# A change to a kernel

A Trainium2 kernel in raw Bass. Each change is traced through the code before it is run; then its result is given, and at the end why.

## The inputs

From the reference program:

~~~python
D_MODEL = 2048
BATCH = 1
SEQ = 256
DEPTH = 1
N_DIFF_HEADS = 8
DIFF_QK_DIM = 64
DIFF_V_DIM = 2 * DIFF_QK_DIM
N_DSA_HEADS = 8
DSA_HEAD_DIM = 128
N_IDX_HEADS = 16
IDX_DIM = 64
INDEX_TOPK = 256
D_FF = ((8 * D_MODEL // 3 + 255) // 256) * 256
ROPE_THETA = 500000.0
ROPE_FRACTION = 4
Q_BLOCK = 128
ADA_CHUNKS = 6
RMS_EPS = 1e-6
DIFF_Q = N_DIFF_HEADS * 2 * DIFF_QK_DIM
DIFF_K = N_DIFF_HEADS * 2 * DIFF_QK_DIM
DIFF_V = N_DIFF_HEADS * DIFF_V_DIM
DSA_Q = N_DSA_HEADS * DSA_HEAD_DIM
DSA_K = DSA_HEAD_DIM
DSA_V = DSA_HEAD_DIM
IDX_Q = N_IDX_HEADS * IDX_DIM
IDX_K = IDX_DIM
IDX_W = N_IDX_HEADS
PROJ_SIZES = (DIFF_Q, DIFF_K, DIFF_V, DSA_Q, DSA_K, DSA_V, IDX_Q, IDX_K, IDX_W)
PROJ_TOTAL = sum(PROJ_SIZES)
MIX_WIDTH = DIFF_V + N_DSA_HEADS * DSA_HEAD_DIM
GRID_W = 64
N_META = 16
EPS = 1e-6
NEG_INF = -1e30
NA_HEADS = 8
NA_HEAD_DIM = 128
NA_WIN_ROWS = 8
NA_WIN_COLS = 16
NA_COL_BLOCK = 16
NA_KEY_COLS = NA_COL_BLOCK + NA_WIN_COLS
MLA_HEADS = 8
MLA_Q_RANK = 512
def setup_inputs(seed=0):
    out = dict(first_inputs(seed))
    for name, value in second_inputs(seed + 1).items():
        if name != "x":
            out[name + "_2"] = value
    return out
def setup_inputs(seed=0):
    import zlib
    import numpy as np
    out = dict(_drawn_inputs(seed))
    spreads = {}
    factors = {'g_ffn_post': 3.429,
     'lambda_q1': 8.0,
     'na_q_g_2': 3.783,
     'na_k_g_2': 3.006,
     'na_meta_bias_2': 11.905,
     'mla_cq_g_2': 4.405,
     'mla_q_g_2': 4.319,
     'mla_k_g_2': 4.763,
     'conv_b_2': 30.433,
     'na_rpb_2': 5.655,
     'na_out_g_2': 2.758,
     'mla_out_g_2': 2.79,
     'ffn_norm_g_2': 4.083}
    for name, (base, spread) in spreads.items():
        noise = np.random.default_rng([zlib.crc32(name.encode()), seed]).standard_normal(out[name].shape)
        drawn = base * np.exp(spread * noise) if base else spread * noise
        out[name] = __import__('jax').numpy.asarray(drawn.astype(out[name].dtype))
    for name, factor in factors.items():
        out[name] = (out[name] * factor).astype(out[name].dtype)
    return out
~~~

## The kernel

This version passes the check below. Parts that the changes do not touch are left out, as marked.

~~~python
import math
from collections import deque
from contextlib import ExitStack
import numpy as np
import concourse.bass as bass
from concourse import mybir
P = 128
F32 = mybir.dt.float32
F32R = mybir.dt.float32r
I32 = mybir.dt.int32
ALU = mybir.AluOpType
ACT = mybir.ActivationFunctionType
AX_X = mybir.AxisListType.X
T = 256
D = 2048
KD = D // P
FF = 5632
NM = 16
L = T + NM
NQ2 = T + 2
MASKED = -1.0e30
TAKEN = -3.0e38
EPS = 1e-6
LAM_INIT = 0.8 - 0.6 * math.exp(0.0)
SLOTS = 9
CHUNK_K = 2
# ... lines 27 to 32 left out
S_BANKS, S_BANK, T_BANK, O_BANK, M_BANK = (3, 4), 4, 5, 6, 7
# ... lines 34 to 47 left out
NCON1 = 6 * P
CON2, NCON2 = {}, 0
# ... lines 50 to 55 left out
    for lo, hi in pairs:
# ... lines 57 to 59 left out
def shape_constants():
# ... lines 61 to 89 left out
    cols = np.where((kc[None] >= start[:, None]) & (kc[None] < start[:, None] + 16), 0.0, MASKED).astype(np.float32)
# ... lines 91 to 96 left out
class Queues:
# ... lines 98 to 112 left out
    def pe(self, fn, after=(), sig=None):
        return self.put("tensor", fn, after, sig, 1)
    def act(self, fn, after=(), sig=None):
        return self.put("scalar", fn, after, sig, 1)
    def dve(self, fn, after=(), sig=None):
        return self.put("vector", fn, after, sig, 1)
    def pool(self, fn, after=(), sig=None):
        return self.put("gpsimd", fn, after, sig, 1)
    def dma(self, out, src, after=(), sig=None):
        return self.put("sync", lambda e: e.dma_start(out, src), after, sig, 16)
# ... lines 123 to 141 left out
    def __init__(self, w, kts, cols, tiles, moving, n, evac, before=None, native=False, later=None, gap=2):
        self.w, self.kts, self.cols, self.tiles = w, kts, cols, tiles
        self.moving, self.n, self.evac, self.before = moving, n, evac, before
        self.native, self.later, self.gap = native, later, gap
def size(shape):
    n = 4
    for s in shape[1:]:
        n *= s
    return (n + 31) // 32 * 32
def build(nc, io, out_dram):
    with ExitStack() as ctx:
        q = Queues(nc, ctx)
        pe, act, dve, pool, dma = q.pe, q.act, q.dve, q.pool, q.dma
        BASE, BYTES = 16512, 212800
        ctx.enter_context(nc.sbuf_tensor("arena", [P, BYTES // 4], F32))
        class Region:
            def __init__(self, off):
                self.off = off
            def new(self, name, shape, dt=F32):
                t = nc.alloc_sbuf_tensor_at(name, shape, dt, offset=self.off)
                self.off += size(shape)
                assert self.off <= BASE + BYTES, (name, self.off - BASE - BYTES)
                return t
        def alias(name, off, shape, dt=F32):
            return nc.alloc_sbuf_tensor_at(name, shape, dt, offset=off)
        R = Region(BASE)
        X = R.new("X", [P, KD, NQ2])
        AH = R.new("AH", [P, KD, L], F32R)
# ... lines 170 to 173 left out
        con0 = R.new("con0", [P, 258])
        vec = R.new("vec", [P, NVEC])
        mod = R.new("mod", [P, 96])
        fold = R.new("fold", [P, 96])
        csil = R.new("csil", [P, 16])
        small = R.new("small", [P, 208])
        MB = R.new("MB", [P, 8, NM])
        rsA = R.new("rsA", [P, L])
# ... lines 182 to 189 stand in the diff
        acc = [R.new(f"acc{i}", [P, 2, CHUNK_W]) for i in range(2)]
# ... lines 191 to 197 stand in the diff
        SQR = R.new("SQR", [P, 4, L])
        slot_off = [raw_off + s * CHUNK_B for s in range(SLOTS)] + [BASE + BYTES - CHUNK_B * (s + 1) for s in range(2)] + [sqr_off]
        raw = [alias(f"raw{s}", o, [P, CHUNK_K, CHUNK_W]) for s, o in enumerate(slot_off)]
        whi = [alias(f"whi{s}", o, [P, CHUNK_K, CHUNK_W], F32R) for s, o in enumerate(slot_off)]
        wlo = [alias(f"wlo{s}", o, [P, CHUNK_K, CHUNK_W], F32R) for s, o in enumerate(slot_off)]
        side_off = R.off
        R.off += SIDE
        p_off = R.off
        ident = con0[:, 0:P]
        ones = con0[:, P:2 * P]
        ps = [ctx.enter_context(nc.psum_tensor(f"ps{b}", [P, 512], F32)) for b in range(8)]
        free = [[] for _ in range(8)]
        def v1(name, i=0):
            return vec[:, VEC[name] + i:VEC[name] + i + 1]
        def vn(name, i, n):
            return vec[:, VEC[name] + i:VEC[name] + i + n]
# ... lines 214 to 217 left out
        def mul(o, a, b, after=(), sig="dve_seq"):
            return dve(lambda e: e.tensor_tensor(o, a, b, ALU.mult), after, sig)
        def add(o, a, b, after=(), sig="dve_seq"):
            return dve(lambda e: e.tensor_tensor(o, a, b, ALU.add), after, sig)
        def sub(o, a, b, after=(), sig="dve_seq"):
            return dve(lambda e: e.tensor_tensor(o, a, b, ALU.subtract), after, sig)
        def vcopy(o, a, after=(), sig="dve_seq"):
            return dve(lambda e: e.tensor_copy(o, a), after, sig)
        def zero(o, after=(), sig="dve_seq"):
            return dve(lambda e: e.memset(o, 0.0), after, sig)
        def ts(o, a, s1, op0, s2=None, op1=None, after=(), sig="dve_seq"):
            if s2 is None:
                return dve(lambda e: e.tensor_scalar(o, a, s1, None, op0), after, sig)
            return dve(lambda e: e.tensor_scalar(o, a, s1, s2, op0, op1), after, sig)
        def stt(o, a, s, op0, b, op1, after=(), sig="dve_seq"):
            return dve(lambda e: e.scalar_tensor_tensor(out=o, in0=a, scalar=s, in1=b, op0=op0, op1=op1), after, sig)
        def add_max(o, a, b, mx, after=(), sig="dve_seq"):
            return dve(lambda e: e.tensor_tensor_reduce(out=o, in0=a, in1=b, scale=1.0, scalar=TAKEN, op0=ALU.add,
                                                        op1=ALU.max, accum_out=mx), after, sig)
        def recip(o, a, after=(), sig="dve_seq"):
            return dve(lambda e: e.reciprocal(o, a), after, sig)
        def acopy(o, a, after=(), sig="act_seq", scale=1.0):
            return act(lambda e: e.activation(o, a, ACT.Copy, scale=scale), after, sig)
        def afn(o, a, f, after=(), sig="act_seq", **kw):
            return act(lambda e: e.activation(o, a, f, **kw), after, sig)
        def mm(o, l, r, start=True, stop=True, after=(), sig=None, shared=False):
            return pe(lambda e: e.matmul(o, l, r, start=start, stop=stop, skip_group_check=shared), after, sig)
        def tr(o, a, k=P, after=(), sig=None):
            return pe(lambda e: e.transpose(o, a, con0[0:k, 0:k]), after, sig)
        bias_dram = nc.dram_tensor("na_bias", (8, 2, P, T), F32, kind="Internal").ap()
# ... lines 248 to 264 left out
        def feed_dma(c):
            if c["kind"] == "ada":
                (src, w), = c["src"]
                dst = raw[c["slot"]][:, :, :].rearrange("p k n -> p (k n)").rearrange("p (k n) -> p k n", n=w)
# ... lines 269 to 286 left out
        def feed_los():
            while los:
                c, lo, r, h, t = los.popleft()
# ... lines 290 to 303 left out
        def plan_mm(group, i):
# ... lines 305 to 307 left out
            src, o = [], 0
# ... lines 309 to 323 left out
        def plan_ada(g, k, wide):
            at["ada"] += 1
            rows, cols = (1, 2) if wide else (CHUNK_K, 1)
# ... lines 327 to 329 left out
        tok = {}
# ... lines 331 to 336 left out
        def spawn(gen, lane=None):
            if lane is None:
                lane = turn[0] % 2
                turn[0] += 1
            lanes[lane].append(gen(lane))
# ... lines 342 to 349 left out
        def unit(keys, gen):
            waiting.append((keys, gen))
        def pipe_step(gap):
# ... lines 353 to 357 left out
            if waiting and step["now"] - step["last"] >= gap and all(k in tok for k in waiting[0][0]):
# ... lines 359 to 369 left out
        def drain():
            while any(lanes) or waiting or active:
                assert pump(), "side tasks wait for one another"
        def need(*keys):
            while any(k not in tok for k in keys):
                yield "wait"
        def wait_for(*keys):
            while any(k not in tok for k in keys):
                assert pump(), keys
        def take_m():
            yield
            while True:
                for b in m_banks:
                    if not m_busy[b] and not evac_due[b] and step["quarter"] - m_given[b] >= 2:
                        m_busy[b] = True
                        return b
                yield "wait"
# ... lines 387 to 390 left out
        def give_m(b, *after):
            free[b] = list(after)
            m_busy[b] = False
            m_given[b] = step["quarter"]
# ... lines 395 to 405 left out
        def run_mm(c):
            g = c["group"]
            if c["first"]:
                if g.before:
                    g.before()
                while any(evac_due[bank] for bank, _, _ in g.tiles):
                    assert pump(), "an evacuation waits"
# ... lines 413 to 457 left out
        def run_ada(c, kk):
            g, k, wide = c["g"], c["k0"] + kk, c["wide"]
            n = acc_of(g)
            while k == 0 and acc_due[n]:
                assert pump(), "a sum waits"
# ... lines 463 to 505 left out
        def rsqrt_steps(dst, total, n, bufs, after, sig="rstd", addend=None, m=None, read=None):
# ... lines 507 to 521 left out
        def t3(w):
            return [tmp[:, j, 0:w] for j in range(3)]
        def sum_squares(src_of, ready_of, count, width, step, dst, n, key, also=()):
# ... lines 525 to 555 left out
        OD = alias("OD", p_off, [P, 2, 8, P])
# ... lines 557 to 561 left out
        DV = R1.new("DV", [P, 2, 8, P])
        SQ = R1.new("SQ", [P, 8, T])
        SK = R1.new("SK", [P, T])
        SV = R1.new("SV", [P, 2, P])
        MI = R1.new("MI", [P, T])
# ... lines 567 to 569 left out
        BH = R1.new("BH", [P, 8, T], F32R)
        BL = R1.new("BL", [P, 8, T], F32R)
        VRAW = R1.new("VRAW", [P, 4, T])
# ... lines 573 to 638 left out
            def gen(lane):
                w = wt[lane][0][:, :]
                yield from need("rope1")
                mb = yield from take_m()
                t = mm(ps[mb][:, 0:T], rot, dst, after=[t_raw, t_con1] + free[mb], sig="rot")
                yield
                a = mul(w, ps[mb][:, 0:T], sin, [t, tok["rope1"], tok.get(("wt", lane))])
                give_m(mb, a)
                c = mul(dst, dst, cos, [t])
                tok["wt", lane] = tok[key] = add(dst, dst, w, [a, c], "roped")
# ... lines 649 to 657 left out
            def gen(lane):
                mb = yield from take_m()
                for k in range(2):
                    t = tr(ps[mb][:, k * P:(k + 1) * P], src[:, k * P:(k + 1) * P], after=[t_raw, t_con0] + free[mb],
                           sig="transposed")
                tok["vraw", slot] = t
                tok[key] = acopy(dst, ps[mb][:, 0:2 * P].rearrange("p (k d) -> p k d", k=2), [t], "v_tok")
                give_m(mb, tok[key])
                yield
# ... lines 667 to 828 left out
        DSA_SCALE = float(P) ** -0.5
        def dsa_unit(h, qt):
            def gen(u):
# ... lines 832 to 856 left out
                hi, lo = B2H[:, h, qt * P:(qt + 1) * P], B2L[:, h, qt * P:(qt + 1) * P]
# ... lines 858 to 880 left out
        def w_in_group(c0, evac, native=False):
# ... lines 882 to 952 left out
        for half in range(2):
# ... lines 954 to 981 left out
        def residual_tiles(Y, width, rs, ga, gs, name, key, after):
            t2 = None
            for k in range(KD + 1):
# ... lines 985 to 991 left out
                if k < KD:
                    tok[name, k] = stt(X[:, k, 0:T], y, ga[:, k:k + 1], ALU.mult, X[:, k, 0:T], ALU.add, [t], name)
                    t2 = acopy(AH[:, k, 0:T], X[:, k, 0:T], [tok[name, k]], "m_hi", scale=gs[:, k:k + 1])
                    yield
        def x1_tiles(lane):
            ga, gsf = fold[:, 16:32], fold[:, 32:48]
            ta = mul(ga, mod[:, 32:48], vn("g_attn_post", 0, 16), [tok["mod", g] for g in range(8, 20)])
            tg = stt(gsf, mod[:, 64:80], 1.0, ALU.add, vn("g_ffn_pre", 0, 16), ALU.mult)
            for j in (T, T + 1):
                t = acopy(AH[:, :, j], mod[:, 48:64], [tok["mod", 15]], "m_hi")
# ... lines 1002 to 1007 stand in the diff
        def from_m1(k):
            wait_for(("m1", k))
            return AH[:, k, 0:NQ2], AL[:, k, 0:NQ2], [tok["m1", k]]
        def sc(i):
            return small[:, 176 + i:177 + i]
        def gate_unit1(i, acc_, done, bank):
            t = mul(G[:, i, 0:T], acc_[:, 0:T], rsB[:, 0:T], [done, tok["rs1"], tok.get(("sg", i))])
            u = vcopy(sc(i), acc_[:, T:T + 1], [tok.get(("sg", i))], "gate_t")
# ... lines 1016 to 1033 left out
        def from_act(w, k0):
            def moving(k):
                wait_for(("act", w, k - k0))
# ... lines 1037 to 1040 left out
        def ffn(names, from_gate, n_gate, from_up, n_up, gate_unit, up_unit, evac_down, rstd, first, down, between):
            wg, wu, wd = [tiled(io[n]) for n in names]
            for part, cgs in enumerate((range(0, 6), range(6, 11))):
                k0 = 4 * cgs[0]
                w = (names[1], part)
                for c in cgs:
                    cols = [(512 * c, 512 * c + 512)]
                    plan_group(Group(wg, all_k, cols, full, from_gate, n_gate, gate_unit(c), first if c == 0 else None, later=[rstd]),
                               between and between(part))
                    plan_group(Group(wu, all_k, cols, up_set, from_up, n_up, up_unit(w, 4 * c - k0, w),
                                     (lambda: wait_for(rstd)) if c == 0 else None, later=[rstd]), between and between(part))
# ... lines 1052 to 1069 left out
        def meta_tokens(lane):
            mg = tmp[:, 0, 0:T].rearrange("p (k t) -> p k t", k=KD)
            sq = tmp[:, 1, 0:T].rearrange("p (k t) -> p k t", k=KD)
# ... lines 1073 to 1091 left out
        def some_ada(part):
            def between():
                if at["mm"] % 5 == 0 and len(rest_ada) > 16 * (1 - part):
                    one_ada()
            return between
        ffn1_gu_end = ffn(("w_gate", "w_up", "w_down"), from_m1, NQ2, from_m1, NQ2, lambda c: gate_unit1, up_unit1, evac_down1,
                          "rs1", start_ffn1, [gate_sums, ffn1_down2], some_ada)
        assert not rest_ada
# ... lines 1100 to 1105 stand in the diff
        KN = R3.new("KN", [P, 8, L])
        BNL = alias("BNL", R3.off, [P, 8, NQ2], F32R)
        VB = R3.new("VB", [P, 3, 8, P])
        rc_ = Region(R3.off)
        BMH = R3.new("BMH", [P, 8, NQ2], F32R)
        BML = R3.new("BML", [P, 8, NQ2], F32R)
# ... lines 1112 to 1115 left out
        assert rc_.off <= R3.off
        KA = R3.new("KA", [P, 8, L])
        VA = R3.new("VA", [P, 3, 8, P])
        rc_ = Region(kn_off)
# ... lines 1120 to 1145 stand in the diff
            gf = fold[:, 48:64]
# ... lines 1147 to 1153 stand in the diff
        def from_m2(n):
            def moving(k):
                wait_for(("m2", k))
# ... lines 1157 to 1197 left out
        def head_roots(lane, items, rows, n, dim):
# ... lines 1199 to 1202 left out
            for i in range(0, len(items) + 2, 2):
# ... lines 1204 to 1206 left out
                for k in range(i, min(i + 2, len(items))):
                    src, _, after, squared = items[k]
                    if squared:
                        tiles[k] = (src, after)
                    else:
                        r = b[k % len(b)]
                        tiles[k] = (r, [afn(r, src, ACT.Square, after + [tok.get(("w", lane)), read.get(k - len(b))], "sq")])
                yield
# ... lines 1215 to 1234 stand in the diff
                dst = QN[:, 4 * c + i, :] if c < 2 else QR[:, i, :]
                key = ("qn32", 4 * c + i) if c < 2 else ("qr32", i)
                tok[key] = mul(dst, acc_[:, 0:NQ2], rsA[:, 0:NQ2], [done, tok["rcq"]], "qup")
                if c == 2 and i == 3:
# ... lines 1239 to 1244 stand in the diff
            def evac(i, acc_, done):
                wait_for("rck")
                h = 4 * (c % 2) + i
                if c < 2:
                    wait_for("rcq")
# ... lines 1250 to 1256 stand in the diff
                spawn(tokens2(o, VB, h, ("vb", h), t, h), 1)
                return [t]
            return evac
        def tokens2(src, dst, h, key, t_raw, slot):
            def gen(lane):
                yield from need("zeros")
                mb = yield from take_m()
                b = ps[mb]
                for k in range(2):
                    t = tr(b[:, k * P:(k + 1) * P], src[:, k * P:(k + 1) * P], after=[t_raw] + free[mb], sig="transposed")
                t = tr(b[0:NM, 2 * P:3 * P], src[:, T:L], sig="transposed")
                tok["v2", slot] = t
                if 4 <= slot < 8:
                    tok[["e2", ("s2", 0), ("a2", 0), ("a2", 1)][slot - 4]] = t
                acopy(dst[:, 0:2, h, :], b[:, 0:2 * P].rearrange("p (k d) -> p k d", k=2), [t], None)
                tok[key] = acopy(dst[0:NM, 2, h, :], b[0:NM, 2 * P:3 * P], [tok["zeros"]], "v_tok")
                give_m(mb, tok[key])
                yield
            return gen
        def mla_roots(lane):
            items = [(QN[:, h, :], sel("sel", h, 8), [tok["qn32", h]], False) for h in range(8)]
            for j in range(4):
# ... lines 1279 to 1285 stand in the diff
                y, v = QR[:, j, :], W[lane][0][:, 0:NQ2]
                t = ts(y, y, v1("mla_q_rope_g"), ALU.mult, after=[tok["qr_sq"]], sig="qr_g")
                mb = yield from take_m()
                m = ps[mb][:, 0:NQ2]
                u = mm(m, c2("rot_mla"), y, after=[t] + free[mb], sig="qr_rot")
                yield
                a = mul(v, m, c2("sin", NQ2), [u, tok["w", lane]])
                give_m(mb, a)
                b = mul(y, y, c2("cos", NQ2), [u])
                tok["w", lane] = tok["qr", j] = add(y, y, v, [a, b], "qr")
            return gen
        def mla_keys(lane):
            yield from need("kr")
            items = [(KN[:, h, :], sel("sel", h, 8), [tok["kn32", h]], False) for h in range(8)]
# ... lines 1300 to 1314 stand in the diff
            n = s.shape[-1]
            mx, nm, sm = [st(u, i)[0:rows] for i in range(3)]
            src = S2[u % 2][0:rows, 0:n]
            if bias is None:
                t1 = dve(lambda e: e.tensor_tensor_reduce(out=src, in0=s, in1=ones[0:rows, 0:1].to_broadcast([rows, n]), scale=1.0,
                                                          scalar=TAKEN, op0=ALU.mult, op1=ALU.max, accum_out=mx),
                         [t, tok.get(("s2", u % 2))], "dve_seq")
# ... lines 1322 to 1332 left out
            t2 = tok["s2", u % 2] = afn(E2[0:rows, 0:n], src, ACT.Exp, [t1, tok.get("e2")], "exps", bias=nm,
                                 scale=rq if bias is None else 1.0, accum_out=sm)
            yield
            rc = st(u, 3)[0:rows]
            t = recip(rc, sm, [t2])
            tok["e2"] = ts(A2[u % 2][0:rows, 0:n], E2[0:rows, 0:n], rc, ALU.mult, after=[t, tok.get(("a2", u % 2))], sig="probs")
# ... lines 1339 to 1394 stand in the diff
                mb = yield from take_m()
                m = ps[mb][:, 0:NQ2]
                t = mm(m, ones, SS[:, 0:NQ2], True, True, [tok["sqs"]] + free[mb], "sq_sum")
                yield
                tok[key] = yield from rsqrt_steps(dst, m, 1024, t3(NQ2), [t], m=mb)
            return gen
        def na_keys(c):
            def gen(lane):
                hs = range(4 * c, 4 * c + 4)
                t = yield from head_roots(lane, [(KA[:, h, :], sel("sel", h % 4, 4), [tok["ka32", h]], False) for h in hs], 4, L, P)
                for h in hs:
                    mb = yield from take_m()
                    m = ps[mb][:, 0:L]
                    u = mm(m, ident[0:4, h % 4:h % 4 + 1].to_broadcast([4, P]), W[lane][2][0:4, :], after=[t] + free[mb], sig="root_rows")
                    tok["w", lane] = u
                    yield
                    tok["ka", h] = stt(KA[:, h, :], KA[:, h, :], fold[:, 94:95], ALU.mult, m, ALU.mult, [u, tok["g_na"]], "na_n")
                    give_m(mb, tok["ka", h])
            return gen
        def na_roots(c):
# ... lines 1415 to 1421 stand in the diff
        def evac_ka(c):
            def evac(i, acc_, done):
                h = 4 * c + i
                tok["ka32", h] = mul(KA[:, h, :], acc_[:, 0:L], rsB[:, :], [done], "ka32")
                if i == 3:
                    spawn(na_keys(c), 1 if c else 2)
                return [tok["ka32", h]]
            return evac
# ... lines 1430 to 1441 stand in the diff
            def evac(i, acc_, done):
                h = 4 * c + i
                wait_for(("va", i) if c else ("vb", i))
                t = mul(SQR[:, i, :], acc_[:, 0:L], rsB[:, :], [done, tok["v2", i]], "va32")
                spawn(tokens2(SQR[:, i, :], VA, h, ("va", h), t, i), 1)
# ... lines 1447 to 1449 left out
        def expand_bias():
            for qt in range(2):
                for r in range(2):
                    src = bass.AP(rpb.tensor, (7 - (2 * qt + r)) * 64 + 15, [[960, 8], [-1, 64], [1, T]])
                    dst = bias_dram[:, qt, 64 * r:64 * r + 64, :]
                    tok["bias_dram"] = q.put("gpsimd", lambda e, dst=dst, src=src: e.dma_start(dst, src),
                                             [tok["x1", KD - 1]], "st_bias", 16)
        def na_bias(h):
            i = h % 3
            b = BIAS[i]
            src = bias_dram[h].rearrange("t p k -> p t k")
            t = q.put("gpsimd", lambda e: e.dma_start(b[:, :, 0:T], src),
                      [tok.get(("bias_free", i)), tok["zeros"], tok["bias_dram"]], f"ld_bias{i}", 16)
            for qt in range(2):
                v = b[:, qt, 0:T].rearrange("p (r c) -> p r c", r=4)
# ... lines 1465 to 1490 stand in the diff
        plan_group(Group(w_in2, all_k, [(3584, 3904)], [(0, 0, 0), (1, 128, 0), (2, 192, 0)], from_m2(L), L, evac_ckv, start_b2))
        plan_group(Group(w_in2, all_k, [(3072, 3584)], full, from_m2(NQ2), NQ2, evac_cq))
        def w_in2_group(c0, n, evac):
            plan_group(Group(w_in2, all_k, [(c0, c0 + 512)], full, from_m2(n), n, evac, gap=GAP2))
# ... lines 1495 to 1497 left out
        def kvup_group(c):
            plan_group(Group(w_kvup, list(range(2)), [(512 * c, 512 * c + 512)], full,
                             lambda k: (CKH[:, k, :], CKL[:, k, :], [tok["ck", k]]), L, evac_kvup(c)))
# ... lines 1501 to 1519 stand in the diff
            tok["pad", name] = zero(lo[:, :, T + 1:NQ2].bitcast(F32), [], "cleared")
        def start_out1():
            pad("bm", BMH, BML)
        def start_out2():
            pad("bn", BNH, BNL)
            spawn(sum_squares(lambda k: X[:, k, :], lambda k: [("x3", k)], KD, NQ2, 2, rsA[:, 0:NQ2], D, "rs3"), 1)
        g2 = vn("ffn_norm_g", 0, 16)
# ... lines 1527 to 1533 stand in the diff
                u = add(X[:, n, :], X[:, n, :], o, [t], "x3")
                if half:
                    tok["x3", n] = u
                    u = acopy(AH[:, n, 0:NQ2], X[:, n, :], [u], "m_hi", scale=g2[:, n:n + 1])
                    tok["m3", n] = stt(AL[:, n, 0:NQ2], X[:, n, :], g2[:, n:n + 1], ALU.mult, AH[:, n, 0:NQ2].bitcast(F32),
# ... lines 1539 to 1545 stand in the diff
                plan_group(Group(w_out, ks, [(512 * c, 512 * c + 512)], full, from_mix, NQ2, evac_out(half, c),
                                 [start_out1, start_out2][half] if c == 0 else None))
        def from_m3(n):
            def moving(k):
# ... lines 1550 to 1553 left out
        def start_ffn2():
            wait_for(("x3", KD - 1))
# ... lines 1556 to 1616 left out
def kernel(**inputs):
# ... lines 1618 to 1640 left out
    meta = a["meta_tokens_2"]
# ... lines 1642 to 1660 left out
    arrays, io = {}, {}
    for name, v in host.items():
        v = np.ascontiguousarray(v)
        arrays[f"in_{name}_dram"] = v
        io[name] = nc.dram_tensor(f"in_{name}_dram", v.shape, mybir.dt.from_np(v.dtype), kind="ExternalInput").ap()
# ... lines 1666 to 1669 left out
~~~

## The check

Each version is built for the chip and then run in the instruction-level simulator with its race detector on. The run must end, and the outputs must be finite and agree with the reference within bounds. A version can fail by a data race, a semaphore race, a deadlock, NaN or inf, wrong values, a read of memory that it has not written, or a refusal by the build. The simulator fills memory that was never written with NaN and refuses most reads of bytes that still belong to an earlier tile.

## Change 1, to the kernel above

~~~diff
--- before.py
+++ after.py
@@ -182,8 +182,12 @@
         rsB = R.new("rsB", [P, L])
         con2 = alias("con2", R.off, [P, NCON2])
         RCK = alias("RCK", R.off + size([P, NCON2]), [P, L])
-        KPE2 = alias("KPE2", R.off + size([P, NCON2]) + 4 * L, [P, L])
-        assert size([P, NCON2]) + 8 * L <= 4 * NCON1 + 16 * T
+        rb = Region(R.off + size([P, NCON2]) + 4 * L)
+        KPE2 = rb.new("KPE2", [P, L])
+        QM, QRM = [rb.new(n, [P, 64]) for n in ("QM", "QRM")]
+        PM, PMN = rb.new("PM", [P, 3, 8]), rb.new("PMN", [P, 4])
+        MBR = rb.new("MBR", [P, 2, NM])
+        assert rb.off - R.off <= 4 * NCON1 + 16 * T
         con1 = R.new("con1", [P, NCON1])
         rope1 = R.new("rope1", [P, 4, T])
         acc_off = R.off
@@ -191,7 +195,7 @@
         rb = Region(acc_off)
         BIAS = [rb.new(f"BIAS{i}", [P, 2, L]) for i in range(3)]
         SSA = rb.new("SSA", [P, L])
-        SQS = rb.new("SQS", [P, P + 2])
+        SQS = rb.new("SQS", [P, P])
         assert rb.off <= R.off
         tmp = R.new("tmp", [P, 3, L])
         sqr_off = R.off
@@ -1002,6 +1006,7 @@
                 sub(AL[:, :, j], mod[:, 48:64], AH[:, :, j].bitcast(F32), [t], "m_lo")
             yield from residual_tiles(MIX, T, rsA, ga, gsf, "x1", "m1", [tok["r_mix"], ta, tg])
             tok["ld_meta"] = dma(MT[:, :, :], io["metaT"], [], "ld_meta")
+            dma(MBR[0:4, :, :], io["na_meta_bias"].rearrange("(c h) m -> h c m", c=2), [tok["x1", KD - 1]], "ld_mb")
             tok["ld_mb"] = dma(MB[:, :, :], io["na_meta_bias"].partition_broadcast(P), [], "ld_mb")
             tok["con2"] = dma(con2[:, :], io["con2"], [tok["x1", KD - 1]], "ld_con2")
             expand_bias()
@@ -1100,6 +1105,7 @@
         R3 = Region(p_off)
         QN = R3.new("QN", [P, 8, NQ2])
         QA = alias("QA", p_off, [P, 8, NQ2])
+        qr_off = R3.off
         QR = R3.new("QR", [P, 4, NQ2])
         BNH = alias("BNH", R3.off, [P, 8, NQ2], F32R)
         kn_off = R3.off
@@ -1120,26 +1126,26 @@
         CQ = rc_.new("CQ", [P, 4, NQ2])
         CK = rc_.new("CK", [P, 2, L])
         assert rc_.off <= kn_off + size([P, 8, L])
-        krz_off = R3.off
-        KRZ = [R3.new(f"KRZ{i}", [P, L]) for i in range(2)]
+        KRP = [R3.new(f"KRP{i}", [P, L]) for i in range(2)]
         KR = R3.new("KR", [P, L])
         r = Region(side_off)
         E2 = r.new("E2", [P, L])
         S2 = [r.new(f"S2{i}", [P, L]) for i in range(2)]
         A2 = [r.new(f"A2{i}", [P, L]) for i in range(2)]
-        pT2 = [r.new(f"pT2{i}", [P, 3, 130]) for i in range(2)]
+        pT2 = [r.new(f"pT2{i}", [P, 3, P]) for i in range(2)]
         SSB = r.new("SSB", [P, L])
-        W = [[r.new(f"W{i}{j}", [P, L]) for j in range((5, 3)[i])] for i in range(2)] + [t3(L)]
+        KRP += [r.new(f"KRP{i}", [P, L]) for i in range(2, 4)]
+        W = [[r.new(f"W{i}{j}", [P, L]) for j in range(3)] for i in range(2)] + [t3(L)]
         assert r.off <= side_off + SIDE, r.off - side_off
         def start_b2():
             wait_for("r_ff", *[("mod", g) for g in range(20, 24)])
             m_banks[:] = [M_BANK, T_BANK, S_BANK]
             for h in range(8):
-                for part in PARTS:
-                    unit([("qr", h // 2), "rq", ("kn", h), ("vb", 7)], mla_unit(h, *part))
+                for qt in range(2):
+                    unit([("qr", h // 2), "rq", ("kn", h), ("vb", 7)], mla_unit(h, qt))
             for h in range(8):
-                for part in PARTS:
-                    unit([("qa", h), ("ka", h), ("va", h)], na_unit(h, *part))
+                for qt in range(2):
+                    unit([("qa", h), ("ka", h), ("va", h), "bm_meta"], na_unit(h, qt))
             spawn(x2_tiles, 0)
             spawn(sum_squares(lambda k: X[:, k, 0:T], lambda k: [("x2", k)], KD, T, 1, rsB[:, 0:T], D, "rs2"), 1)
         def x2_tiles(lane):
@@ -1147,7 +1153,7 @@
             tg = mul(gf, mod[:, 80:96], vn("g_ffn_post", 0, 16), [tok["mod", g] for g in range(20, 24)])
             yield from residual_tiles(FFB, T, rsA, gf, gm, "x2", "m2", [tok["r_ff"], tg, tok["m2_meta"]])
             last = [tok["x2", KD - 1]]
-            for o in [pT2[0][:, :, :], pT2[1][:, :, :], KRZ[0][:, :], KRZ[1][:, :], SSA[:, :], SSB[:, :], VB[:, 2, :, :], VA[:, 2, :, :]]:
+            for o in [pT2[0][:, :, :], pT2[1][:, :, :], QM[:, :], QRM[:, :], PM[:, :, :], PMN[:, :], SSA[:, :], SSB[:, :], VB[:, 2, :, :], VA[:, 2, :, :]]:
                 tok["zeros"] = pool(lambda e, o=o: e.memset(o, 0.0), last, "zeros")
             for h in range(3):
                 na_bias(h)
@@ -1215,20 +1221,21 @@
             return (yield from rsqrt_steps(b[2][0:rows], o, dim, [x[0:rows] for x in b[0:3]], [read[len(items) - 1]], m=mb))
         def sel(name, i, rows):
             return con2[:, CON2[name] + 7 - i:CON2[name] + 7 - i + rows]
-        def root_columns(lane, t, rows, dst, scale, key):
+        def root_columns(lane, t, rows, dst, last, scale, key):
             w = W[lane][2]
+            u = acopy(last, w[0:rows, T:T + 1], [t], "rq", scale=scale)
             mb = yield from take_m()
             for i in range(2):
-                tr(ps[mb][:, rows * i:rows * i + rows], w[0:rows, i * P:(i + 1) * P], k=rows, after=[t] + free[mb])
-            t = tr(ps[mb][0:1, 2 * rows:3 * rows], w[0:rows, T:T + 1], k=rows, sig="transposed")
+                t = tr(ps[mb][:, rows * i:rows * i + rows], w[0:rows, i * P:(i + 1) * P], k=rows, after=[t] + free[mb], sig="transposed")
             tok["w", lane] = t
             yield
-            v = ps[mb][:, 0:3 * rows].rearrange("p (i h) -> p i h", i=3)
-            acopy(dst[:, 0:2, :], v[:, 0:2, :], [t], None, scale=scale)
-            tok[key] = acopy(dst[0:1, 2, :], v[0:1, 2, :], [], "rq", scale=scale)
+            tok[key] = acopy(dst, ps[mb][:, 0:2 * rows].rearrange("p (i h) -> p i h", i=2), [t, u], "rq", scale=scale)
             give_m(mb, tok[key])
-        RQ = small[:, 96:120].rearrange("p (i h) -> p i h", i=3)
-        RQN = small[:, 120:144].rearrange("p (i h) -> p i h", i=3)
+        RQ = small[:, 96:112].rearrange("p (i h) -> p i h", i=2)
+        RQN = small[:, 112:128].rearrange("p (i h) -> p i h", i=2)
+        RQM = small[0:8, 128:129]
+        def rqn_meta(c):
+            return small[0:4, 130 + c:131 + c]
         def evac_qup(c):
             def evac(i, acc_, done):
                 wait_for("rcq")
@@ -1239,6 +1246,7 @@
                     spawn(mla_roots, 0)
                     for j in range(4):
                         spawn(mla_rope(j), 0)
+                    spawn(mla_meta, 0)
                 return [tok[key]]
             return evac
         def evac_kvup(c):
@@ -1250,7 +1258,7 @@
                     tok["kn32", h] = mul(KN[:, h, :], acc_[:, 0:L], RCK[:, :], [done, tok["rck"]], "kvup")
                     if h == 7:
                         spawn(mla_keys, 2)
-                        spawn(out_norm(rsA[:, 0:NQ2], "r_mla", [("bm", hh, 1) for hh in range(8)], SSA), 2)
+                        spawn(out_norm(rsA[:, 0:NQ2], "r_mla", ["bm_meta"] + [("bm", hh, 1) for hh in range(8)], SSA), 2)
                     return [tok["kn32", h]]
                 o = SQR[:, i, :] if c == 2 else [E2, S2[0], A2[0], A2[1]][i][:, :]
                 t = mul(o, acc_[:, 0:L], RCK[:, :], [done, tok["rck"]] + ([tok.get(("sqr", i))] if c == 2 else []), "kvup")
@@ -1279,7 +1287,7 @@
                 items += [(QR[:, h // 2, :], sel(f"sel{h % 2}", h, 8), [tok["qr32", h // 2]], False) for h in (2 * j, 2 * j + 1)]
             t = yield from head_roots(lane, items, 8, NQ2, 192)
             tok["qr_sq"] = t
-            yield from root_columns(lane, t, 8, RQ, MLA_SCALE, "rq")
+            yield from root_columns(lane, t, 8, RQ, RQM, MLA_SCALE, "rq")
         def mla_rope(j):
             def gen(lane):
                 yield from need("qr_sq")
@@ -1300,15 +1308,13 @@
             items.append((KPE2[:, :], c2("pe8", 8), [tok["kpe2"]], True))
             t = yield from head_roots(lane, items, 8, L, 192)
             for h in range(8):
-                if h > 1:
-                    yield from need(("mla_s", h - 2))
                 mb = yield from take_m()
                 m = ps[mb][:, 0:L]
                 u = mm(m, ident[0:8, h:h + 1].to_broadcast([8, P]), W[lane][2][0:8, :], after=[t] + free[mb], sig="root_rows")
                 tok["w", lane] = u
                 yield
                 rows = slice(64 * (h % 2), 64 * (h % 2) + 64)
-                mul(KRZ[h % 2][rows, :], KR[rows, :], m[rows, :], [u, tok["kr"], tok["zeros"], tok.get(("mla_s", h - 2))])
+                mul(KRP[h // 2][rows, :], KR[rows, :], m[rows, :], [u, tok["kr"]])
                 tok["kn", h] = stt(KN[:, h, :], KN[:, h, :], fold[:, 93:94], ALU.mult, m, ALU.mult, [u, tok["g_mla"]], "kn")
                 give_m(mb, tok["kn", h])
         def softmax_e(u, rows, s, bias, rq, t, free_bias=None):
@@ -1339,56 +1345,109 @@
             yield
             yield
             return tok["e2"]
-        def softmax_t(u, rows, b, c0, wide, t):
+        def softmax_t(u, qt, t):
             a = A2[u % 2]
-            cols = slice(c0, c0 + rows)
             after = [t] + free[T_BANK]
-            if wide:
-                for k in range(2):
-                    tr(ps[T_BANK][:, k * rows:(k + 1) * rows], a[0:rows, k * P:(k + 1) * P], k=rows, after=after)
-            k0 = T if wide else 0
-            t1 = tr(ps[T_BANK][0:NM, 2 * rows:3 * rows], a[0:rows, k0:k0 + NM], k=rows, after=after, sig="transposed")
+            for k in range(2):
+                tr(ps[T_BANK][:, k * P:(k + 1) * P], a[:, k * P:(k + 1) * P], after=after)
+            t1 = tr(ps[T_BANK][0:NM, 2 * P:3 * P], a[:, T:L], sig="transposed")
             tok["a2", u % 2] = t1
             yield
-            prev = [t1, tok.get(("pT2", b)), tok["zeros"]]
-            if wide:
-                acopy(pT2[b][:, 0:2, cols], ps[T_BANK][:, 0:2 * rows].rearrange("p (k q) -> p k q", k=2), prev, None)
-            t1 = acopy(pT2[b][0:NM, 2, cols], ps[T_BANK][0:NM, 2 * rows:3 * rows], prev, "pT_copy")
+            acopy(pT2[qt][:, 0:2, :], ps[T_BANK][:, 0:2 * P].rearrange("p (k q) -> p k q", k=2),
+                  [t1, tok.get(("pT2", qt)), tok["zeros"]], None)
+            t1 = acopy(pT2[qt][0:NM, 2, :], ps[T_BANK][0:NM, 2 * P:3 * P], [], "pT_copy")
             free[T_BANK] = [t1]
             yield
             return t1
         def weigh(h, qt, V, tv, BHI, BLO, SS, g, name, t, also):
-            n = P + qt
-            o = ps[O_BANK][:, 0:n]
+            o = ps[O_BANK][:, 0:P]
+            cols = slice(qt * P, (qt + 1) * P)
             for k in range(3):
-                t1 = mm(o, V[:, k, h, :], pT2[qt][:, k, 0:n], k == 0, k == 2, [t, tv] + free[O_BANK], "weighed")
+                t1 = mm(o, V[:, k, h, :], pT2[qt][:, k, :], k == 0, k == 2, [t, tv] + free[O_BANK], "weighed")
             tok["pT2", qt] = t1
-            hi, lo = BHI[:, h, qt * P:qt * P + n], BLO[:, h, qt * P:qt * P + n]
+            hi, lo = BHI[:, h, cols], BLO[:, h, cols]
             t1 = acopy(hi, o, [t1] + also, "mix_hi", scale=g)
-            t2 = afn(SQS[:, 0:n], o, ACT.Square, [tok.get("sqs")], "sq")
+            t2 = afn(SQS[:, :], o, ACT.Square, [tok.get("sqs")], "sq")
             yield
             t1 = stt(lo, o, g, ALU.mult, hi.bitcast(F32), ALU.subtract, [t2], "mix_lo")
             free[O_BANK] = [t1]
-            ss = SS[:, qt * P:qt * P + n]
-            tok["sqs"] = add(ss, ss, SQS[:, 0:n], [t2, tok["zeros"]], "mix_ss")
+            tok["sqs"] = add(SS[:, cols], SS[:, cols], SQS[:, :], [t2, tok["zeros"]], "mix_ss")
             tok[name, h, qt] = t1
+        def meta_query(lane, hs, scores, n, softmax, V, tv, p_at, BHI, BLO, SS, g, key, also):
+            r = len(hs)
+            src, e = [W[lane][i][0:r, 0:n] for i in range(2)]
+            mb = yield from take_m()
+            o = ps[mb][0:r, 0:n]
+            for i, h in enumerate(hs):
+                t = scores(o, h, i, free[mb] if i == 0 else [])
+                if i % 2:
+                    yield
+            mx, nm, sm, rc = [small[0:r, 132 + i:133 + i] for i in range(4)]
+            t, scale = softmax(src, o, mx, nm, [t, tok.get(("w", lane))])
+            give_m(mb, t)
+            yield
+            t = afn(e, src, ACT.Exp, [t], "exps", bias=nm, scale=scale, accum_out=sm)
+            yield
+            t = recip(rc, sm, [t])
+            t = ts(e, e, rc, ALU.mult, after=[t], sig="probs")
+            mb = yield from take_m()
+            blocks = [(k, min(P, n - k)) for k in range(0, n, P)]
+            for j, (k, w) in enumerate(blocks):
+                t1 = tr(ps[mb][0:w, j * r:(j + 1) * r], e[:, k:k + w], k=r, after=[t] + free[mb], sig="transposed")
+            tok["w", lane] = t1
+            yield
+            for j, (k, w) in enumerate(blocks):
+                t = acopy(p_at(j)[0:w, :], ps[mb][0:w, j * r:(j + 1) * r], [t1, tok["zeros"], tok.get("p_meta")], "pT_copy")
+            give_m(mb, t)
+            mb = yield from take_m()
+            o = ps[mb][:, 0:r]
+            for i, h in enumerate(hs):
+                for j in range(len(blocks)):
+                    t1 = mm(o[:, i:i + 1], V[:, j + 3 - len(blocks), h, :], p_at(j)[:, i:i + 1], i == 0 and j == 0,
+                            j == len(blocks) - 1, [t, tv(h)] + free[mb], "weighed", shared=True)
+                if i % 2:
+                    yield
+            tok["p_meta"] = t1
+            m, q2 = W[lane][2][:, 0:r], W[lane][2][:, 16:16 + r]
+            t2 = afn(q2, o, ACT.Square, [t1, tok["w", lane]], "sq")
+            t1 = mul(m, o, g, [t1, tok["w", lane]])
+            give_m(mb, t1, t2)
+            hi, lo = BHI[:, hs[0]:hs[0] + r, T], BLO[:, hs[0]:hs[0] + r, T]
+            t1 = acopy(hi, m, [t1] + also, "mix_hi")
+            s1 = small[:, 136:137]
+            t2 = dve(lambda e_: e_.reduce_sum(s1, q2, AX_X), [t2], "dve_seq")
+            tok["sqs"] = add(SS[:, T:T + 1], SS[:, T:T + 1], s1, [t2, tok["zeros"]], "mix_ss")
+            yield
+            tok["w", lane] = tok[key] = sub(lo, m, hi.bitcast(F32), [t1], "mix_lo")
         MLA_SCALE = 192.0 ** -0.5
-        PARTS = ((0, P, 0), (T, T + 1, None), (P, T, 1))
-        def mla_unit(h, c0, c1_, qt):
+        def mla_unit(h, qt):
             def gen(u):
                 yield from pipe_banks()
-                j, rows = h // 2, c1_ - c0
-                s = ps[S_BANK][0:rows, 0:L]
-                mm(s, QN[:, h, c0:c1_], KN[:, h, :], True, False, [tok["kn", h], tok["qr", j]] + free[S_BANK])
-                t = mm(s, QR[:, j, c0:c1_], KRZ[h % 2][:, :], False, True, [], "scores")
+                cols, half = slice(qt * P, (qt + 1) * P), slice(64 * (h % 2), 64 * (h % 2) + 64)
+                s = ps[S_BANK][:, 0:L]
+                mm(s, QN[:, h, cols], KN[:, h, :], True, False, [tok["kn", h], tok["qr", h // 2]] + free[S_BANK])
+                t = mm(s, QR[half, h // 2, cols], KRP[h // 2][half, :], False, True, [], "scores")
                 if qt == 1:
                     tok["mla_s", h] = t
                 yield
-                t = yield from softmax_e(u, rows, s, None, RQ[0:rows, 2 if qt is None else qt, h:h + 1], t)
-                t = yield from softmax_t(u, rows, 0 if qt == 0 else 1, 0 if qt is not None else P, True, t)
-                if qt is not None:
-                    yield from weigh(h, qt, VB, tok["vb", h], BMH, BML, SSA, v1("mla_out_g", h), "bm", t, [])
+                t = yield from softmax_e(u, P, s, None, RQ[:, qt, h:h + 1], t)
+                t = yield from softmax_t(u, qt, t)
+                yield from weigh(h, qt, VB, tok["vb", h], BMH, BML, SSA, v1("mla_out_g", h), "bm", t, [])
             return gen
+        def mla_meta(lane):
+            yield from need(*[("kn", h) for h in range(8)], *[("qr", j) for j in range(4)], ("vb", 7))
+            t = vcopy(QM[:, 0:64:9], QN[:, :, T], [tok["zeros"], tok["qn32", 7]])
+            t = vcopy(QRM[0:64, 0:64:18], QR[0:64, :, T], [tok["qr", 3]])
+            tok["q_meta"] = vcopy(QRM[64:P, 9:64:18], QR[64:P, :, T], [], "q_meta")
+            def scores(o, h, i, after):
+                mm(o, QM[:, 8 * h:8 * h + 8], KN[:, h, :], h == 0, False, [tok["q_meta"], tok["kn", h]] + after)
+                return mm(o, QRM[:, 8 * h:8 * h + 8], KRP[h // 2][:, :], False, h == 7, sig="scores")
+            def softmax(src, o, mx, nm, after):
+                t = dve(lambda e: e.tensor_tensor_reduce(out=src, in0=o, in1=ones[0:8, 0:1].to_broadcast([8, L]), scale=1.0,
+                                                         scalar=TAKEN, op0=ALU.mult, op1=ALU.max, accum_out=mx), after, "dve_seq")
+                return ts(nm, mx, RQM, ALU.mult, -1.0, ALU.mult, [t, tok["rq"]], "row_max"), RQM
+            yield from meta_query(lane, range(8), scores, L, softmax, VB, lambda h: tok["vb", h], lambda j: PM[:, j, :],
+                                  BMH, BML, SSA, vn("mla_out_g", 0, 8), "bm_meta", [])
         def out_norm(dst, key, heads, SS):
             def gen(lane):
                 yield from need(*heads)
@@ -1415,7 +1474,7 @@
             def gen(lane):
                 hs = range(4 * c, 4 * c + 4)
                 t = yield from head_roots(lane, [(QA[:, h, :], sel("sel", h % 4, 4), [tok["qa32", h]], False) for h in hs], 4, NQ2, P)
-                yield from root_columns(lane, t, 4, RQN[:, :, 4 * c:4 * c + 4], float(P) ** -0.5, "rqn")
+                yield from root_columns(lane, t, 4, RQN[:, :, 4 * c:4 * c + 4], rqn_meta(c), float(P) ** -0.5, "rqn")
                 for h in hs:
                     tok["qa", h] = tok["rqn"]
             return gen
@@ -1430,12 +1489,13 @@
         def evac_qa(c):
             def evac(i, acc_, done):
                 h = 4 * c + i
-                wait_for(("mla_s", h))
-                tok["qa32", h] = mul(QA[:, h, :], acc_[:, 0:NQ2], rsB[:, 0:NQ2], [done, tok["mla_s", h]], "qa32")
+                wait_for(("mla_s", h), "q_meta")
+                tok["qa32", h] = mul(QA[:, h, :], acc_[:, 0:NQ2], rsB[:, 0:NQ2], [done, tok["mla_s", h], tok["q_meta"]], "qa32")
                 if i == 3:
                     spawn(na_roots(c), 0)
+                    spawn(na_meta(c), 0)
                 if h == 7:
-                    spawn(out_norm(rsB[:, 0:NQ2], "r_na", [("bn", hh, 1) for hh in range(8)], SSB), 2)
+                    spawn(out_norm(rsB[:, 0:NQ2], "r_na", [("bn_meta", 0), ("bn_meta", 1)] + [("bn", hh, 1) for hh in range(8)], SSB), 2)
                 return [tok["qa32", h]]
             return evac
         def evac_va(c):
@@ -1465,26 +1525,34 @@
                 pool(lambda e, v=v: e.tensor_tensor(v, v, c2("cols", 64).unsqueeze(1).to_broadcast([P, 4, 64]), ALU.add),
                      [t, tok["con2"]], "na_bias")
                 tok["bias", h] = pool(lambda e, qt=qt: e.tensor_copy(b[:, qt, T:L], MB[:, h, :]), [tok["ld_mb"]], "na_bias")
-        def na_unit(h, c0, c1_, qt):
+        def na_unit(h, qt):
             def gen(u):
-                rows = c1_ - c0
                 def free_bias(t):
                     tok["bias_free", h % 3] = t
                     if h + 3 < 8:
                         na_bias(h + 3)
-                k0 = T if qt is None else 0
-                s = ps[S_BANK][0:rows, 0:L - k0]
-                t = mm(s, QA[:, h, c0:c1_], KA[:, h, k0:L], after=[tok["qa", h], tok["ka", h]] + free[S_BANK], sig="scores")
-                yield
-                bias = MB[0:1, h, :] if qt is None else BIAS[h % 3][:, qt, :]
-                t = yield from softmax_e(u, rows, s, (bias, [tok["ld_mb"], tok["bias", h]]),
-                                         RQN[0:rows, 2 if qt is None else qt, h:h + 1], t, free_bias if qt == 1 else None)
-                b = 0 if qt == 0 else 1
-                if qt is None and "col128" not in tok:
-                    tok["col128"] = tok["pT2", 1] = zero(pT2[1][:, 0:2, P:P + 1], [tok["pT2", 1]], "cleared")
-                t = yield from softmax_t(u, rows, b, 0 if qt is not None else P, qt is not None, t)
-                if qt is not None:
-                    yield from weigh(h, qt, VA, tok["va", h], BNH, BNL, SSB, v1("na_out_g", h), "bn", t, [tok["bm", 7, 1]])
+                s = ps[S_BANK][:, 0:L]
+                t = mm(s, QA[:, h, qt * P:(qt + 1) * P], KA[:, h, :], after=[tok["qa", h], tok["ka", h]] + free[S_BANK], sig="scores")
+                yield
+                t = yield from softmax_e(u, P, s, (BIAS[h % 3][:, qt, :], [tok["bias", h]]), RQN[:, qt, h:h + 1], t,
+                                         free_bias if qt == 1 else None)
+                t = yield from softmax_t(u, qt, t)
+                yield from weigh(h, qt, VA, tok["va", h], BNH, BNL, SSB, v1("na_out_g", h), "bn", t, [tok["bm", 7, 1], tok["bm_meta"]])
+            return gen
+        def na_meta(c):
+            def gen(lane):
+                hs = range(4 * c, 4 * c + 4)
+                yield from need("bm_meta", ("bm", 7, 1), *[(n, h) for h in hs for n in ("qa", "ka", "va")])
+                t = zero(QM[:, 0:16], [tok["p_meta"]])
+                t = vcopy(QM[:, 0:16:5], QA[:, 4 * c:4 * c + 4, T], [t, tok["qa", 4 * c]], "q_meta")
+                def scores(o, h, i, after):
+                    return mm(o, QM[:, 4 * i:4 * i + 4], KA[:, h, T:L], i == 0, i == 3, [t, tok["ka", h]] + after, "scores")
+                def softmax(src, o, mx, nm, after):
+                    t1 = acopy(src, o, after, "scaled", scale=rqn_meta(c))
+                    t1 = add_max(src, src, MBR[0:4, c, :], mx, [t1, tok["ld_mb"]])
+                    return ts(nm, mx, -1.0, ALU.mult, after=[t1], sig="row_max"), 1.0
+                yield from meta_query(lane, hs, scores, NM, softmax, VA, lambda h: tok["va", h], lambda j: PMN[:, :],
+                                      BNH, BNL, SSB, vn("na_out_g", 4 * c, 4), ("bn_meta", c), [tok["bm", 7, 1], tok["bm_meta"]])
             return gen
         ring[:] = range(5)
         w_in2, w_qup, w_kvup, w_out = tiled(io["w_in_2"]), tiled(io["w_q_up"]), tiled(io["w_kv_up"]), tiled(io["w_out_2"])
@@ -1501,19 +1569,17 @@
         w_in2_group(1024, L, evac_ka(0))
         for c in range(3):
             qup_group(c)
-        for c in (2, 3):
+        for c in (2, 3, 0, 1):
             kvup_group(c)
         w_in2_group(1536, L, evac_ka(1))
-        for c in (0, 1):
-            kvup_group(c)
         w_in2_group(2048, L, evac_va(0))
         w_in2_group(2560, L, evac_va(1))
         w_in2_group(0, NQ2, evac_qa(0))
         w_in2_group(512, NQ2, evac_qa(1))
         def from_mix(k):
             hi, lo, name, h = (BNH, BNL, "bn", k) if k < 8 else (BMH, BML, "bm", k - 8)
-            wait_for((name, h, 0), (name, h, 1))
-            return hi[:, h, :], lo[:, h, :], [tok[name, h, 0], tok[name, h, 1], tok["pad", name]]
+            wait_for((name, h, 0), (name, h, 1), meta := "bm_meta" if k >= 8 else ("bn_meta", h // 4))
+            return hi[:, h, :], lo[:, h, :], [tok[name, h, 0], tok[name, h, 1], tok[meta], tok["pad", name]]
         def pad(name, hi, lo):
             wait_for((name, 0, 0))
             zero(hi[:, :, T + 1:NQ2].bitcast(F32), [tok[name, 0, 0]], "cleared")
@@ -1527,7 +1593,7 @@
         def evac_out(half, c):
             def evac(i, acc_, done):
                 n = 4 * c + i
-                o = FO[:, i % 2, :]
+                o = FO[:, i, :]
                 r, key = ((rsA, "r_mla"), (rsB, "r_na"))[half]
                 wait_for(key)
                 t = mul(o, acc_[:, 0:NQ2], r[:, 0:NQ2], [done, tok[key]], "out_t")
@@ -1539,7 +1605,7 @@
                                        ALU.subtract, [u], "m_lo")
                 return [t]
             return evac
-        FO = alias("FO", krz_off, [P, 2, NQ2])
+        FO = alias("FO", qr_off, [P, 4, NQ2])
         for half in range(2):
             for c in range(4):
                 ks = list(range(8, 16)) if half == 0 else list(range(8))
~~~

### Trace

1. The diff, in order.
 - Arena: `QM`, `QRM`, `PM`, `PMN`, `MBR` are placed behind `KPE2` over con1/rope1. `SQS` narrows to 128.
 - A DMA into `MBR[0:4]` joins signal `ld_mb`.
 - `qr_off` is recorded. `KRZ` (2) becomes `KRP` (4, two in the side area), `W[0]` drops from 5 to 3 tiles, and `pT2` narrows to 128.
 - Units go from three parts to two. The meta query moves to `mla_meta` and `na_meta` on lane 0 through `meta_query`, using banks from `take_m`.
 - `root_columns` writes meta roots to `small[0:8,128]` and `small[0:4,130+c]`.
 - `mla_unit` contracts 64 rows of QR and KRP.
 - kvup order becomes 2,3,0,1 before `evac_ka(1)`. `from_mix` and `out_norm` also wait for meta keys. `FO` has four tiles over QR.

2. Does the packed region fit? The additions are 256+256+96+32+128 = 768 bytes, against 3072+4096 = 7168 available. `NCON2` is left out, so the total cannot be formed. The side area loses two `W` tiles, gains two `KRP` tiles and shrinks both `pT2` tiles, so it does not grow.

3. `ld_mb`: can a partial count satisfy the wait? The MBR and MB DMAs each add 16, and the stored token is the second, so it stands for 32, which is every increment of both. The Trainium skill's DMA page warns about intermediate counts; 32 is not one. MBR waits for `("x1", KD-1)`, as con2 over the same area does. The source `(c h) m -> h c m` gives `MBR[h,c]` head 4c+h, the row that `MBR[0:4, c, :]` uses.

4. Is `QM` laid out correctly? `0:64:9` gives 0,9,...,63, eight columns. Block h spans 8h..8h+7 and its only nonzero column is h. `QRM[0:64, 0:64:18]` gives 0,18,36,54 (heads 0,2,4,6), and `9:64:18` on rows 64..127 gives 9,27,45,63 (heads 1,3,5,7). Pool zeroes both, and the first vcopy waits for `tok["zeros"]`. The NA form `0:16:5` gives 0,5,10,15 in blocks of four, after a zero that waits for `p_meta`, a PE token later than the MLA scores that read QM.

5. `KRP`: head h writes rows 64(h%2).. of `KRP[h//2]`, so eight heads fill four tiles and no reuse wait is needed; removing the `mla_s` need is consistent. The unit reads only its own half, behind `tok["kn", h]`. `mla_meta` reads all 128 rows: at h=0 it needs head 1's half, and `q_meta` is a DVE operation issued after `need` saw all eight `kn`. Each KRP mul is earlier on that strict FIFO engine. The 64-row operands both start at partition 0 or 64, legal row groups.

6. Do a K=128 and a K=64 matmul into one bank conflict? They are one accumulation, first with start True and then False. The skill's TensorE page says matmuls start and complete in program order; its PSUM warning concerns different row tiles of one tiling mode, while these are a full-array matmul followed by a half.

7. Three-tile `W[0]`: `r = b[k % len(b)]` waits on `read.get(k - len(b))`. The lines that fill `read` are left out. Lane 2 already runs the same loop with three tiles, and the index follows `len(b)`. No printed line uses `W[0][3]`.

8. `root_columns`: `u` reads `w` on ACT while `tok["w"]` is a PE token. Could a later writer overtake it? `tok[key]` waits for u. The next head_roots squares are on ACT behind u, and the DVE root write follows PE reads of those squares. `mla_meta` reaches W[2] after its own ACT exp. Closed.

9. `meta_query`, MLA: scores are [8,272], start at h=0 and stop at h=7. `ts` waits for `rq`, and exp uses scale RQM and bias -max·rq. Transposes have widths 128,128,16 into columns 0:8, 8:16, 16:24, and the copies go to PM blocks 0,1,2, whose remaining rows are zero. NA: one block of 16, `V` index 0+3-1 = 2, the meta block.

10. Weighing with one start: i=0,j=0 clears the bank's bits. Column 1 then overwrites at j=0 and adds at j=1,2, and so on to column 7. This is the PSUM page's idiom of `first_mm` only on the first matmul with disjoint columns. `shared=True` skips the group check.

11. After weighing, `t2 = afn(q2, o, ACT.Square, [t1, ...])` and `t1 = mul(m, o, g, [t1, ...])` wait only for the PE token. Do ACT and DVE then read one bank together? Yes, nothing orders them. They write different columns (16.. and 0..) of `W[lane][2]`, and `give_m(mb, t1, t2)` holds the bank for both. No bytes conflict, both being reads of `o`. The PSUM page warns that read against read in one bank × quadrant still raises a collision on silicon. The check is the simulator's race detector, and no printed line shows whether it counts two reads. This stays a real risk.

12. The tail: hi is an ACT copy of `m`, and `sub` waits for it. `reduce_sum` of q2 waits for Square, and the add to `SS[:, T]` waits for that sum. `tok["sqs"]` stays a DVE token, so the next unit's SQS write is still ordered after the last reader. Column T of BMH/BNH is written only here, T+1 by `pad`.

13. Overwrites. QA over QN: `evac_qa` waits for `mla_s` and `q_meta`, so QN's column T has been copied. BNH over KN and BNL over VB: NA writes wait for `bm_meta` and `("bm",7,1)`, later than every KN and VB read. FO over QR: the mul waits for `r_mla`, whose heads include `bm_meta` and all `bm` of qt=1. NA does not touch QR.

14. Deadlock? Lane 0 runs mla_roots, ropes, mla_meta, na_roots(0), na_meta(0), na_roots(1), na_meta(1). `mla_meta` needs kn (lane 2) and vb (lane 1), both from kvup groups planned before qa. `na_meta(0)` needs bm 7, produced by units that need nothing further from lane 0. `na_roots(1)` may be delayed, yet `evac_qa(1)` needs only `mla_s` and `q_meta`. No cycle appears; pump's inner rules are left out.

15. kvup order: V groups 2,3 still precede 0,1, and `evac_ka(1)` touches KA, apart from the CK tiles. `meta := ...` as a call argument is valid, and `h // 4` picks the NA half.

16. Weighing: no certain fault was found. The riskiest new access is the pair in step 11. As data it is closed by `give_m(mb, t1, t2)` and the separate columns of W; as a bank conflict it stays open. QR's reuse is closed by the mul's wait for `tok[key]`. The forecast is a pass, with a bank conflict the leading alternative.

Verdict before the run: it passes the check (chance of passing: 64 in 100).

### Result

The version failed with a data race.

~~~text
PsumBankConflict: PSUM bank conflict (core 0): Activation READ(ps7) and the earlier DVE READ(ps7) both use PSUM bank 7, partitions 0-31, and nothing orders them: the earlier instruction is DVE instruction #1857 and engine Activation is only synchronized with DVE instructions through #1854.
Prior Instruction I-10184 : DVE TensorTensor wait:S[weighed]>=117 out=[dt.float32@W02_191_set:[[272, 128], [1, 8]]] in=[dt.float32@ps7_set:[[512, 128], [1, 8]], dt.float32@vec_54_set+217:[[417, 128], [1, 8]]] op=AluOpType.mult  update:S[dve_seq]++1
Current Instruction I-4738 : ACT Activation wait:S[weighed]>=117 out=[dt.float32@W02_191_set+16:[[272, 128], [1, 8]]] in=[dt.float32@ps7_set:[[512, 128], [1, 8]], 0, 1, 0] func=ActivationFunctionType.Square  update:S[sq]++1
~~~

## Trying a fix

Step 11 found it: ACT Square writes `q2` (`W02` from 16) and DVE `mul` writes `m`, both reading `ps7` after only `weighed>=117`. Synchronization through #1854 misses DVE #1857. Making `mul` wait for `t2` orders them; `na_meta` shares the lines.

~~~diff
--- before.py
+++ after.py
@@ -1411,5 +1411,5 @@
             m, q2 = W[lane][2][:, 0:r], W[lane][2][:, 16:16 + r]
             t2 = afn(q2, o, ACT.Square, [t1, tok["w", lane]], "sq")
-            t1 = mul(m, o, g, [t1, tok["w", lane]])
+            t1 = mul(m, o, g, [t1, t2, tok["w", lane]])
             give_m(mb, t1, t2)
             hi, lo = BHI[:, hs[0]:hs[0] + r, T], BLO[:, hs[0]:hs[0] + r, T]
~~~

The DVE read of `o` now starts only after the Square has finished, and `give_m(mb, t1, t2)` still holds the bank for both. The Square waits for nothing later on DVE, so no cycle arises. No tile, bank or signal is added. The remaining risk is a second fault that this one hid, in the `na_meta` calls or the reuse of QR by `FO`; the printed orderings there look closed. Chance of passing: 85 in 100.

The patched version passed the check.

The run confirms that no fault is reported with `mul` waiting for `t2`; the patched version was not run on a chip. The patch cures the fault for both callers, `mla_meta` and `na_meta`, since the edited line is in `meta_query`. It gives up only the overlap of the two reads of `o`, which the bank rule forbids anyway. No part of the change is taken back, and the printed code shows no second place to mend.

## Why change 1 failed

The deciding rule is on the Trainium skill's PSUM page: two engines on one bank × quadrant must be ordered, reads against reads included. That page measured ScalarE-read with VectorE-read raising `PSUM_COLLISION`, with mostly wrong data for colliding readers. Before the change the meta column went through `weigh`, where the DVE `stt` waits for `[t2]`, the Square. A chip would be exposed whenever the two reads overlap.

The trace in hindsight. Step 11 found the exact pair, then left it open because "no printed line shows whether it counts two reads". Step 16 forecast a pass on that doubt. The rule that step 11 itself cites, that reads against reads collide, was reason enough to forecast a failure. The code also shows the discipline: in `weigh`, the `stt` that reads `o` on DVE waits for the ACT Square that reads the same bank, and that Square follows the `acopy` on its own engine. `meta_query` had replaced this chain with two equal waits.

Step 5 rests the KRP data on DVE being a strict FIFO engine. The skill's Vector page warns that queue order alone does not make written data visible, so that step needed the semaphore argument. No fault there was reported.

To carry over. When two different engines access one PSUM bank in the same 32-partition quadrant, reads against reads included, check that some chain of waits orders the two accesses; a shared wait on the matmul and separate output columns do not order them.
